# A change to a kernel

A Trainium2 kernel in raw Bass. Each change is traced through the code before it is run; then its result is given, and at the end why.

## The inputs

From the reference program:

~~~python
D_MODEL = 1024
BATCH = 1
SEQ = 512
DEPTH = 1
N_FOURIER_GROUPS = 4
FOURIER_GROUP_DIM = 128
FOURIER_WIDTH = N_FOURIER_GROUPS * FOURIER_GROUP_DIM
DIL_PATTERNS = ((128, 1), (512, 4), (2048, 16))
N_DIL_GROUPS = 3
HEADS_PER_DIL_GROUP = 4
DIL_HEAD_DIM = 64
DIL_HEADS = N_DIL_GROUPS * HEADS_PER_DIL_GROUP
DIL_WIDTH = DIL_HEADS * DIL_HEAD_DIM
DIL_OUT_WIDTH = HEADS_PER_DIL_GROUP * DIL_HEAD_DIM
MEM_LEN = 256
MEM_HEADS = 4
MEM_HEAD_DIM = 128
MEM_WIDTH = MEM_HEADS * MEM_HEAD_DIM
N_BRANCHES = 3
COL_A_END = FOURIER_WIDTH
COL_B_END = COL_A_END + 3 * DIL_WIDTH
COL_C_END = COL_B_END + MEM_WIDTH
COL_TOTAL = COL_C_END + N_BRANCHES * D_MODEL
REL_BUCKETS = 32
REL_MAX_DIST = 1024
PEER_HEADS = 8
PEER_KEYS = 128
PEER_EXPERTS = PEER_KEYS * PEER_KEYS
PEER_QUERY_DIM = 128
PEER_HALF = PEER_QUERY_DIM // 2
PEER_TOPK = 16
PEER_CHUNK = 128
ALPHA = (2.0 * DEPTH) ** 0.25
BETA = (8.0 * DEPTH) ** -0.25
LN_EPS = 1e-5
NEG_INF = -1e30
_drawn_inputs = setup_inputs
def setup_inputs(seed: int = 0) -> dict:
    key = jax.random.key(seed)
    ks = jax.random.split(key, 24)
    f32 = jnp.float32
    def nrm(k, shape, scale):
        return jax.random.normal(k, shape, f32) * scale
    return {
        "x": nrm(ks[0], (BATCH, SEQ, D_MODEL), 1.0),
        "mem": nrm(ks[1], (BATCH, MEM_LEN, D_MODEL), 1.0),
        "rel_bias": nrm(ks[2], (REL_BUCKETS, DIL_HEADS), 0.5),
        "ln0_g": 1.0 + nrm(ks[3], (D_MODEL,), 0.02),
        "ln0_b": nrm(ks[4], (D_MODEL,), 0.02),
        "w_in": nrm(ks[5], (DEPTH, D_MODEL, COL_TOTAL), D_MODEL ** -0.5),
        "b_in": nrm(ks[6], (DEPTH, COL_TOTAL), 0.02),
        "w_a": nrm(ks[7], (DEPTH, FOURIER_WIDTH, D_MODEL), FOURIER_WIDTH ** -0.5),
        "w_b": nrm(ks[8], (DEPTH, DIL_OUT_WIDTH, D_MODEL), DIL_OUT_WIDTH ** -0.5),
        "w_c": nrm(ks[9], (DEPTH, MEM_WIDTH, D_MODEL), MEM_WIDTH ** -0.5),
        "w_mem_kv": nrm(ks[10], (DEPTH, D_MODEL, 2 * MEM_WIDTH), D_MODEL ** -0.5),
        "w_o": nrm(ks[11], (DEPTH, D_MODEL, D_MODEL), BETA * D_MODEL ** -0.5),
        "ln1_g": 1.0 + nrm(ks[12], (DEPTH, D_MODEL), 0.02),
        "ln1_b": nrm(ks[13], (DEPTH, D_MODEL), 0.02),
        "w_pq": nrm(ks[14], (DEPTH, D_MODEL, PEER_HEADS * PEER_QUERY_DIM), D_MODEL ** -0.5),
        "sub_keys1": nrm(ks[15], (DEPTH, PEER_KEYS, PEER_HALF), PEER_HALF ** -0.5),
        "sub_keys2": nrm(ks[16], (DEPTH, PEER_KEYS, PEER_HALF), PEER_HALF ** -0.5),
        "u_tab": nrm(ks[17], (DEPTH, PEER_EXPERTS, D_MODEL), D_MODEL ** -0.5),
        "v_tab": nrm(ks[18], (DEPTH, PEER_EXPERTS, D_MODEL), BETA),
        "ln2_g": 1.0 + nrm(ks[19], (DEPTH, D_MODEL), 0.02),
        "ln2_b": nrm(ks[20], (DEPTH, D_MODEL), 0.02),
    }
def setup_inputs(seed=0):
    import zlib
    import numpy as np
    out = dict(_drawn_inputs(seed))
    spreads = {}
    factors = {'b_in': 3.191, 'ln2_g': 2.836, 'ln2_b': 2.949}
    for name, (base, spread) in spreads.items():
        noise = np.random.default_rng([zlib.crc32(name.encode()), seed]).standard_normal(out[name].shape)
        drawn = base * np.exp(spread * noise) if base else spread * noise
        out[name] = __import__('jax').numpy.asarray(drawn.astype(out[name].dtype))
    for name, factor in factors.items():
        out[name] = (out[name] * factor).astype(out[name].dtype)
    return out
~~~

## The kernel

This version passes the check below. Parts that the changes do not touch are left out, as marked.

~~~python
from contextlib import ExitStack
import math
import numpy as np
import concourse.bass as bass
from concourse import mybir
F32 = mybir.dt.float32
F32R = mybir.dt.float32r
F16 = mybir.dt.float16
U32 = mybir.dt.uint32
I32 = mybir.dt.int32
ALU = mybir.AluOpType
ACT = mybir.ActivationFunctionType
AX = mybir.AxisListType
P = 128
# ... lines 15 to 18 left out
GT = 2
GW = GT * P
# ... lines 21 to 28 left out
HD = 64
# ... lines 30 to 35 left out
ALPHA = 2.0 ** 0.25
EPS = 1e-5
RSQRT_GUESS = float(0x5F3759DF)
HEADS = 8
TOPK = 16
KEYS = 128
# ... lines 42 to 44 left out
GATHER = (0, 1)
DENSE = (2, 3)
DN = len(DENSE) * HEADS
GN = len(GATHER) * HEADS
STEPS = DN + GN
ROWS = 5
TAB_RING = 3
KEY_ROWS = KEYS
CHUNKS = 2
CW = KEYS // CHUNKS
BT = 8
BATCHES = GW // BT
LAG = TOPK + 9
PAIRS_IN = GN * TOPK + LAG
TOP_AT = 6
GATE_UP = 2.0 ** 15
# ... lines 61 to 70 stand in the diff
SPLIT = list(QK) + list(QC)
PAIRS = TILES * DIL_HEADS
BRANCH_ORDER = [(2 * jj + i, b) for jj in range(DK // 2) for b in range(3) for i in range(2)]
BRANCH_AT = {key: n for n, key in enumerate(BRANCH_ORDER)}
SIGS = 4
EARLY_GATES = 2
EARLY_NEXT = 8
def tail_pairs(n):
    if n < YO_UNITS:
        return max(0, YO_PAIRS * (n - FIRST_TOPS) // (YO_UNITS - 1 - FIRST_TOPS))
    return min(TAIL_PAIRS, YO_PAIRS + (n + 1 - YO_UNITS) // 2)
def chunk_pairs(c):
    return TAIL_PAIRS + TOP_PAIRS + REST_PAIRS + (X_PAIRS[0] + V_PAIRS[0] if c else 0)
def x_pairs(c, b):
    return chunk_pairs(c) + X_PAIRS[c] * b // BATCHES
def v_pairs(c, i):
    return x_pairs(c, BATCHES) + V_PAIRS[c] * i // CW
class Units:
    def __init__(self):
        self.index, self.bank, self.reader, self.ordinal, self.before = {}, {}, {}, {}, {}
        self.emptied = {"act": 0, "dve": 0}
        self.owner = [None] * BANKS
        self.turn = 0
    def add(self, key, reader, bank=None, width=1):
        if bank is None:
            bank, self.turn = self.turn, (self.turn + 1) % BANKS
        self.before[key] = {self.owner[b] for b in range(bank, bank + width)} - {None}
        for b in range(bank, bank + width):
            self.owner[b] = key
        self.index[key], self.bank[key], self.reader[key] = len(self.index), bank, reader
        self.emptied[reader] += 1
        self.ordinal[key] = self.emptied[reader]
# ... lines 103 to 114 left out
def query_units(g):
    out = [(("h1T", tile, q), "act") for tile in GROUPS[g] for q in range(2)]
    for n in range(HEADS):
# ... lines 118 to 120 left out
    return out + score_units(g, HEADS - 1)
def tail_units():
    first, second = gate_units(0), gate_units(1)
    return (first + out_units(0) + second[:EARLY_NEXT] + query_units(0) + second[EARLY_NEXT:] + out_units(1)
            + query_units(1))
def dense_units():
    out = []
    for e in range(CW):
# ... lines 129 to 136 stand in the diff
                out.append((("S", (c + 1) * CW + i), "act"))
    return out
def plan():
    u = Units()
    for m in range(2):
# ... lines 142 to 172 left out
    for i in range(PAIRS + 1):
        if i + 1 < PAIRS:
            u.add(("S0", i + 1), "act", bank=2 * ((i + 1) % 2), width=2)
        if i == PAIRS:
            for n, (key, reader) in enumerate(tail[:EARLY_GATES]):
                u.add(key, reader, bank=n)
        if i >= 1:
            u.add(("O", i - 1), "dve", bank=6 + i % 2)
        if i < PAIRS:
            u.add(("T0", i), "act", bank=4)
            u.add(("T1", i), "dve", bank=5)
# ... lines 184 to 195 stand in the diff
def chunk_of(key):
    what, g = key[0:2]
    if what == "h1T":
        return None
# ... lines 200 to 206 left out
def chunk_plan():
# ... lines 208 to 217 left out
    for key, _ in tail_units():
# ... lines 219 to 223 left out
    for i, (key, last) in enumerate(c):
        slot = i % RING if i < late else (i - late) % LATE_RING
        loads[slot] = loads.get(slot, 0) + 1
        out.append((key, last, slot, held.get(slot), 16 * loads[slot]))
        held[slot] = last
    return out, late
def build(nc, x, mem, rel_bias, ln0_g, ln0_b, w_in, b_in, w_a, w_b, w_c, w_mem_kv, w_o,
          ln1_g, ln1_b, w_pq, sub_keys1, sub_keys2, u_tab, v_tab, ln2_g, ln2_b,
# ... lines 232 to 237 stand in the diff
    units, (chunks, late) = plan(), chunk_plan()
    chunk_at = {c[0]: c for c in chunks}
    ctx = ExitStack()
    with ctx:
        def sb(name, shape, dt=F32):
            return ctx.enter_context(nc.sbuf_tensor(name, shape, dt))
        def sem(name):
            return ctx.enter_context(nc.semaphore(name))
# ... lines 246 to 255 left out
        def at(kb, size):
            return arena[:, kb * K:(kb + size) * K]
        h = at(0, 16).rearrange("p (r d) -> p r d", r=TILES)
        hT = at(16, 16).rearrange("p (k s) -> p k s", k=DK)
        gains = at(32, 8).rearrange("p (a d) -> p a d", a=2)
        slot01 = at(40, 16).rearrange("p (s k n) -> p s k n", s=2, k=DK)
        o_0 = at(56, 5).rearrange("p (k s) -> p k s", k=10)
        merged = at(66, 12).rearrange("p (k s) -> p k s", k=DK)
        sig = at(78, 6).rearrange("p (b s) -> p b s", b=SIGS)
        part = at(84, 3).rearrange("p (b s) -> p b s", b=2)
        qT = at(61, 3).rearrange("p (b s) -> p b s", b=2)
        scores = [at(170, 16).rearrange("p (s k) -> p s k", s=GN), at(88, 16).rearrange("p (s k) -> p s k", s=DN)]
        u_ring = at(104, 4 * ROWS).rearrange("p (j d) -> p j d", j=ROWS)
        v_ring = at(124, 4 * ROWS).rearrange("p (j d) -> p j d", j=ROWS)
        ut_ring = at(144, 4 * TAB_RING).rearrange("p (j k e) -> p j k e", j=TAB_RING, k=DK)
        vt_ring = at(156, 4 * TAB_RING).rearrange("p (j d) -> p j d", j=TAB_RING)
        acts = at(40, 64).rearrange("p (e t) -> p e t", e=CW)
# ... lines 273 to 281 stand in the diff
        kT = at(138, 4).rearrange("p (t s) -> p t s", t=4)
        vm = at(142, 4).rearrange("p (m n) -> p m n", m=2)
        v_sb = at(94, 12).rearrange("p (r n) -> p r n", r=TILES)
        B0 = DIL_HEADS * TABLES * P
        bias = arena[:, 66 * K:66 * K + B0].rearrange("p (h j m) -> p h j m", h=DIL_HEADS, j=TABLES)
        prob = at(84, 8).rearrange("p (b k) -> p b k", b=2)
        probT = at(178, 8).rearrange("p (b j q) -> p b j q", b=2, j=8)
        zaT = at(66, 8).rearrange("p (g s) -> p g s", g=4)
        pq = at(74, 16).rearrange("p (r g c) -> p r g c", r=TILES, g=4)
# ... lines 291 to 298 left out
        h_back = u_ring[:, 0:GT, :]
# ... lines 300 to 316 left out
        v12, i12 = sb("v12", [P, 2, TOPK]), sb("i12", [P, 2, TOPK], U32)
        best, pos = sb("best", [P, STEPS, TOPK]), sb("pos", [P, TOPK], U32)
        ab = sb("ab", [P, 2, TOPK], U32)
        iota_f, iota_u = sb("iota_f", [P, TOPK]), sb("iota_u", [P, TOPK], U32)
        iota_x = sb("iota_x", [P, KEYS, BT], F16)
        e12 = sb("e12", [P, 2, TOPK])
        keys_of = sb("keys_of", [P, 2, DN, TOPK])
        experts = sb("experts", [P, GN, TOPK], U32)
        neg_max = sb("neg_max", [P, STEPS])
        gate, gate_sum = sb("gate", [P, STEPS, TOPK]), sb("gate_sum", [P, STEPS])
        gate_inv = sb("gate_inv", [P, STEPS])
        dots, act, coef = sb("dots", [P, 2, TOPK]), sb("act", [P, 2, TOPK]), sb("coef", [P, 2, TOPK])
# ... lines 329 to 336 stand in the diff
        gain_in, ln2_in = sem("gain_in"), sem("ln2_in")
        onehot_in, mask_in, chan_in, fourier_in = sem("onehot_in"), sem("mask_in"), sem("chan_in"), sem("fourier_in")
        beta_out, beta_copied, bias_in = sem("beta_out"), sem("beta_copied"), sem("bias_in")
        ring_in = [sem(f"ring_in{j}") for j in range(RING)]
        full = sem("psum_full")
        emptied = {"act": sem("act_emptied"), "dve": sem("dve_emptied")}
        consts = sem("consts")
        split_ready = sem("split_ready")
        h0_ready, h1_ready = sem("h0_ready"), sem("h1_ready")
        nm_ready, exp_ready, prob_ready = sem("nm_ready"), sem("exp_ready"), sem("prob_ready")
        dve_step = sem("dve_step")
        u_landed = [sem(f"u_landed{j}") for j in range(ROWS)]
        v_landed = [sem(f"v_landed{j}") for j in range(ROWS)]
        u_used, v_used = sem("u_used"), sem("v_used")
        ut_landed = [sem(f"ut_landed{j}") for j in range(TAB_RING)]
        vt_landed = [sem(f"vt_landed{j}") for j in range(TAB_RING)]
        vt_used = sem("vt_used")
        expert_ready, best_ready, gate_ready = sem("expert_ready"), sem("best_ready"), sem("gate_ready")
# ... lines 355 to 361 stand in the diff
        def two_banks(key, lo, hi):
            b = units.bank[key]
            return ps[:, b:b + 2, :].rearrange("p a b -> p (a b)")[:, lo:hi]
        def wait_full(eng, key):
            eng.wait_ge(full, units.index[key] + 1)
        def wait_done(eng, key):
            eng.wait_ge(emptied[units.reader[key]], units.ordinal[key])
        def tokens(g):
            return slice(GROUPS[g][0] * P, GROUPS[g][0] * P + WIDTHS[g])
        def attended_of(r):
            return o[0] if r == 0 else o[1][:, :, (r - 1) * P:r * P]
        def query(g, n):
            return qT[:, (g * HEADS + n) % 2, 0:WIDTHS[g]]
# ... lines 375 to 388 left out
        def _(sp):
            row = lambda a: a.rearrange("(a n) -> a n", a=1).broadcast_to([P, D])
            sp.dma_start(mem_sb, mem[0].rearrange("(m p) d -> p m d", p=P)).then_inc(mem_in, 16)
            def load(i):
                key, _, slot, before, _ = chunks[i]
                what, n = key[0:2]
                if before is not None:
                    wait_full(sp, before)
# ... lines 397 to 402 left out
            for r in range(TILES):
                sp.dma_start(h[:, r, :], x_rows[r]).then_inc(x_in, 16)
            for i in range(1, 5):
                load(i)
            wait_full(sp, ("beta", 5))
            sp.dma_start(cos_t, c_cos.rearrange("(r p) s -> p r s", p=P)).then_inc(fourier_in, 16)
            sp.dma_start(sin_t, c_sin.rearrange("(r p) s -> p r s", p=P)).then_inc(fourier_in, 16)
            for i in range(5, 8):
                load(i)
            sp.wait_ge(beta_out, 16)
# ... lines 413 to 416 left out
            wait_full(sp, ("z", 2 * QK[-1] + 1))
            sp.wait_ge(beta_copied, 16)
# ... lines 419 to 424 left out
            wait_full(sp, ("Yo", 1, DK - 1, 2))
            def u_table(e):
                if e >= TAB_RING:
                    wait_full(sp, ("S", e - TAB_RING))
                sp.dma_start(ut_ring[:, e % TAB_RING], u_cols[e]).then_inc(ut_landed[e % TAB_RING], 16)
            def v_table(e):
                if e >= TAB_RING:
                    sp.wait_ge(vt_used, e - TAB_RING + 1)
                sp.dma_start(vt_ring[:, e % TAB_RING, :], v_tab[0, e * KEYS:(e + 1) * KEYS, :]
                             ).then_inc(vt_landed[e % TAB_RING], 16)
            for e in range(TAB_RING):
                u_table(e)
            sp.wait_ge(h1_ready, TILES)
            sp.dma_start(h_kept.rearrange("p (r d) -> p r d", r=GT), h[:, GT:TILES, :]).then_inc(h_out, 16)
# ... lines 439 to 452 stand in the diff
            for n, t in enumerate(GATHER):
                sp.wait_ge(out_ready, n + 1)
                sp.dma_start(out_rows[t], h[:, t, :]).then_inc(out_stored, 16)
            for n, t in enumerate(DENSE):
                sp.wait_ge(out_ready, GT + n + 1)
                sp.dma_start(out_rows[t], h_back[:, n, :]).then_inc(out_stored, 16)
            sp.wait_ge(out_stored, 16 * TILES)
        @block.gpsimd
        def _(pool):
# ... lines 462 to 464 left out
            nc.gpsimd.iota(iota_w, [[1, KEYS], [0, BT]], base=0, channel_multiplier=0).then_inc(consts, 1)
# ... lines 466 to 469 left out
            nc.gpsimd.tensor_copy(iota_x[:], iota_w).then_inc(consts, 1)
# ... lines 471 to 477 left out
            pool.dma_start(gains[:, 0, :], row(ln0_g).broadcast_to([P, D])).then_inc(gain_in, 16)
            pool.dma_start(gains[:, 1, :], row(ln0_b).broadcast_to([P, D])).then_inc(gain_in, 16)
            pool.dma_start(chan, c_chan).then_inc(chan_in, 16)
            v_lo = VV[0] * CHUNK
            pool.dma_start(v_bias, row(b_in[0, v_lo:v_lo + 768]).broadcast_to([P, 768])).then_inc(chan_in, 16)
# ... lines 483 to 485 left out
            pool.dma_start(gains[:, 0, :], row(ln1_g[0]).broadcast_to([P, D])).then_inc(gain_in, 16)
            pool.dma_start(gains[:, 1, :], row(ln1_b[0]).broadcast_to([P, D])).then_inc(gain_in, 16)
# ... lines 488 to 511 left out
        def _(pe):
# ... lines 513 to 519 left out
            def mm(dst, lhsT, rhs, start, stop):
                return nc.tensor.matmul(dst, lhsT, rhs, start=start, stop=stop, skip_group_check=True)
            def product(key, dst, pairs):
                begin(key)
                for n, (lhsT, rhs) in enumerate(pairs):
                    last = mm(dst, lhsT, rhs, n == 0, n == len(pairs) - 1)
                last.then_inc(full, 1)
            def transposes(key, srcs):
                begin(key)
                for n, src in enumerate(srcs):
                    last = nc.tensor.transpose(bank(key, n * P, (n + 1) * P), src, ident[:])
                last.then_inc(full, 1)
# ... lines 532 to 570 left out
            for r in range(TILES):
                for gg in range(2):
                    key = ("PQ", r, gg)
                    begin(key)
                    for g in range(2):
                        last = mm(bank(key, g * 256, (g + 1) * 256), zaT[:, 2 * gg + g, r * P:(r + 1) * P], chan,
                                  True, True)
                    last.then_inc(full, 1)
            wait_done(pe, ("PQ", TILES - 1, 1))
            pe.wait_ge(fourier_in, 32)
            for g in range(4):
                key = ("Y", g)
                begin(key)
                for lo, table, part_of in ((0, cos_t, pq[:, :, g, 0:P]), (EVEN, sin_t, pq[:, :, g, P:2 * P])):
                    for r in range(TILES):
                        last = mm(bank(key, lo, lo + table.shape[2]), part_of[:, r, :], table[:, r, :],
                                  r == 0, r == TILES - 1)
                last.then_inc(full, 1)
            def project_split(n):
                pe.wait_ge(split_ready, 2 * (1 + SPLIT.index(n // 2) + 1))
# ... lines 591 to 600 left out
            def raw_scores(i):
# ... lines 602 to 604 left out
                rows = slice(HD * (hd % 2), HD * (hd % 2) + HD)
                toks = slice(r * P, (r + 1) * P)
                mm(two_banks(key, 768, 1024), zT[:, 12 + hd, toks], kT[:, hd, :], True, True)
                mm(two_banks(key, 0, 512), zT[rows, hd // 2, toks], zT[rows, 6 + hd // 2, :], True, True)
                for g in (1, 2):
                    last = mm(two_banks(key, 384 + 128 * g, 512 + 128 * g), zT[rows, 2 * g + hd // 2, toks],
                              zT[rows, 6 + 2 * g + hd // 2, toks], True, True)
                last.then_inc(full, 1)
            def attended(i):
# ... lines 614 to 622 left out
                for m in range(2):
                    last = mm(bank(key, P, 2 * P), vm[:, m, hd * P:(hd + 1) * P], probT[:, i % 2, 6 + m, :],
                              m == 0, m == 1)
                last.then_inc(full, 1)
            def tail_unit(key):
# ... lines 628 to 657 left out
                elif what == "SC":
# ... lines 659 to 661 left out
                    for i, tile in enumerate(score_tiles(g)[half]):
                        r = tile - GROUPS[g][0]
                        last = mm(bank(key, i * 2 * KEYS, (i + 1) * 2 * KEYS), query(g, n)[:, r * P:(r + 1) * P],
                                  KK[:], True, True)
                    last.then_inc(full, 1)
# ... lines 667 to 692 left out
                        transposes((f"T{t}", i), [prob[:, i % 2, c * P:(c + 1) * P] for c in range(4 * t, 4 * t + 4)])
            wait_done(pe, ("O", PAIRS - 1))
            for key, _ in tail[EARLY_GATES:]:
                tail_unit(key)
            def table_dots(e):
# ... lines 698 to 716 stand in the diff
                        last = mm(y_ps[:, r, half * 512:(half + 1) * 512],
                                  acts[:, e % CW, r * P:(r + 1) * P],
                                  vt_ring[:, e % TAB_RING, half * 512:(half + 1) * 512], e == 0, e == KEYS - 1)
                last.then_inc(vt_used, 1)
            for e in range(CW):
                table_dots(e)
# ... lines 723 to 734 stand in the diff
                        table_dots((c + 1) * CW + i)
        @block.scalar
        def _(sca):
            done = emptied["act"]
            def take(key, dst, src, func=ACT.Copy, **kw):
                wait_full(sca, key)
                nc.scalar.activation(dst, src, func, **kw).then_inc(done, 1)
# ... lines 742 to 750 left out
            wait_done(sca, ("bT",))
            wait_done(sca, ("beta", 5))
# ... lines 753 to 760 left out
            def exps(i):
                sca.wait_ge(nm_ready, i + 1)
                if i >= 2:
                    wait_full(sca, ("T1", i - 2))
# ... lines 765 to 767 left out
                nc.scalar.activation(prob[:, i % 2, 768:1024], two_banks(key, 768, 1024), ACT.Exp, scale=SCALE_C,
                                     bias=nm[:, i % 2, 1:2], accum_out=sums[:, i % 2, 1:2]).then_inc(done, 1)
            exps(0)
            for i in range(PAIRS):
                if i + 1 < PAIRS:
                    exps(i + 1)
                if i >= 2:
                    wait_full(sca, ("O", i - 2))
                take(("T0", i), probT[:, i % 2, 0:4, :], quads(bank(("T0", i))))
            def tail_unit(key):
                what, g = key[0:2]
                if what == "G":
                    j, b = key[2:]
                    at_n = BRANCH_AT[j, b]
                    if at_n >= SIGS or g >= 1:
                        wait_done(sca, ("Yo", g - (at_n < SIGS)) + BRANCH_ORDER[at_n - SIGS])
# ... lines 784 to 788 left out
                elif what == "Q":
                    n = key[2]
                    if n >= 2:
                        wait_full(sca, score_units(g, n - 2)[-1][0])
                    elif g >= 1:
                        wait_full(sca, score_units(g - 1, HEADS - 2 + n)[-1][0])
# ... lines 795 to 802 left out
            def gates_of(s):
                sca.wait_ge(best_ready, s + 1)
                nc.scalar.activation(gate[:, s, :], best[:, s, :], ACT.Exp, bias=neg_max[:, s:s + 1],
                                     accum_out=gate_sum[:, s:s + 1]).then_inc(gate_ready, 1)
            def activate(s):
                sca.wait_ge(u_used, (s + 1) * TOPK)
                nc.scalar.activation(act[:, s % 2, :], dots[:, s % 2, :], ACT.Gelu).then_inc(act_ready, 1)
            def after_pairs(lo, hi):
                for p in range(lo, hi):
                    s, k = divmod(p, TOPK)
                    if k == TOPK - 1 and s < GN:
                        activate(s)
                    if k == TOP_AT and s + 2 < GN:
                        gates_of(s + 2)
            def table_acts(e):
# ... lines 818 to 823 stand in the diff
                    tail_unit(key)
                elif key[1] == 1:
                    if n == FIRST_TOPS:
                        for s in range(2):
                            gates_of(s)
                    if n >= FIRST_TOPS + 2:
                        after_pairs(tail_pairs(n - 3), tail_pairs(n - 2))
                    n += 1
            after_pairs(tail_pairs(n - 3), TAIL_PAIRS)
            top_pairs = lambda e: TAIL_PAIRS + min(TOP_PAIRS, e * TOP_PAIRS // 36)
            rest_pairs = lambda e: top_pairs(CW) + REST_PAIRS * max(0, e - 34) // (CW - 34)
            for e in range(CW):
                if e == EXP_AT:
                    sca.wait_ge(logits_ready, 1)
                    nc.scalar.activation(gate[:, GN:STEPS, :], gate[:, GN:STEPS, :], ACT.Exp).then_inc(exps_ready, 1)
                table_acts(e)
# ... lines 840 to 853 stand in the diff
            class Chain:
                def __init__(self, base):
                    self.base, self.n = base, 0
                def value(self):
                    return self.base + self.n
                def add(self, *ins):
                    for x in ins:
                        x.then_inc(dve_step, 1)
                        self.n += 1
                def wait(self):
                    dve.wait_ge(dve_step, self.value())
                def link(self, *ins):
                    self.add(*ins)
                    self.wait()
# ... lines 868 to 902 left out
            nc.vector.tensor_copy(KK[HD:P, P:2 * P], bank(("KK",), 0, P)[HD:P]).then_inc(done, 1)
            dve.wait_ge(mask_in, 16)
            for b in range(6):
# ... lines 906 to 908 left out
                nc.vector.scalar_tensor_tensor(out=beta[:, lo:hi], in0=bank(key, 0, hi - lo)[0:DIL_HEADS],
                                               scalar=1.0 / SCALE_B, in1=mask[:, lo:hi], op0=ALU.mult,
                                               op1=ALU.add).then_inc(done, 1)
# ... lines 912 to 914 left out
            def split_weights(n):
# ... lines 916 to 920 left out
                for i in range(2):
                    rows = slice(4 * i, 4 * i + 4)
# ... lines 923 to 926 left out
            for r in range(TILES):
                for gg in range(2):
                    key = ("PQ", r, gg)
                    wait_full(dve, key)
                    nc.vector.tensor_copy(pq[:, r, 2 * gg:2 * gg + 2, :], bank(key).rearrange("p (g c) -> p g c", g=2)
                                          ).then_inc(done, 1)
            dve.wait_ge(beta_out, 16)
            half = P // 2
            for g in range(4):
# ... lines 936 to 945 left out
                nc.vector.tensor_copy(tile_of(0)[:, 0:P:half], bank(key, ODD, EVEN)).then_inc(done, 1)
# ... lines 947 to 968 left out
            def normalise(i):
# ... lines 970 to 974 left out
                nc.vector.tensor_scalar(prob[:, i % 2, 768:1024], prob[:, i % 2, 768:1024], rinv[:, i % 2, 1:2],
                                        None, ALU.mult).then_inc(prob_ready, 1)
            def take_attended(i):
# ... lines 978 to 980 left out
                rows = slice(HD * (hd % 2), HD * (hd % 2) + HD)
                nc.vector.tensor_copy(attended_of(r)[rows, 4 + hd // 2, :], bank(key, 0, P)[rows])
                nc.vector.tensor_copy(attended_of(r)[:, 6 + hd, :], bank(key, P, 2 * P)).then_inc(done, 1)
# ... lines 984 to 986 left out
            for b in range(3):
                for r in range(TILES):
                    key = ("v", b, r)
                    wait_full(dve, key)
                    nc.vector.tensor_tensor(v_sb[:, r, b * CHUNK:(b + 1) * CHUNK], bank(key, 0, CHUNK),
                                            v_bias[:, b * CHUNK:(b + 1) * CHUNK], ALU.add).then_inc(done, 1)
                if b == 0:
                    normalise(0)
            for i in range(PAIRS + 1):
# ... lines 996 to 1001 left out
                if i < PAIRS:
# ... lines 1003 to 1005 left out
                    nc.vector.tensor_copy(probT[:, i % 2, 4:8, :], quads(bank(("T1", i)))).then_inc(done, 1)
            def tail_unit(key):
                what, g = key[0:2]
                wait_full(dve, key)
                if what == "Yo":
# ... lines 1011 to 1013 left out
                    into, gated = merged[:, j, 0:m], part[:, n % 2, 0:m]
                    if b == 0:
                        nc.vector.tensor_tensor(into, sig[:, n % SIGS, 0:m], bank(key, 0, m), ALU.mult
                                                ).then_inc(done, 1)
                    else:
                        c.link(nc.vector.tensor_tensor(gated, sig[:, n % SIGS, 0:m], bank(key, 0, m), ALU.mult))
                        wait_done(dve, ("Yo", g, j, b - 1))
                        nc.vector.tensor_tensor(into, into, gated, ALU.add).then_inc(done, 1)
                elif what == "WO":
# ... lines 1023 to 1025 left out
                    nc.vector.scalar_tensor_tensor(out=h[:, tile, cols], in0=h[:, tile, cols], scalar=ALPHA,
                                                   in1=bank(key, 0, CHUNK), op0=ALU.mult, op1=ALU.add
                                                   ).then_inc(done, 1)
                elif what == "ET":
# ... lines 1030 to 1035 left out
                    nc.vector.tensor_tensor(gateT[:, 1, cols], scaled[:, r, :], gateT[:, 0, cols], ALU.subtract
                                            ).then_inc(done, 1)
# ... lines 1038 to 1040 left out
            def top_halves(s):
                if s < GN:
                    wait_done(dve, ("SC", s // HEADS, s % HEADS, s // HEADS))
                else:
                    wait_done(dve, ("SC", 1, s % HEADS, 0))
                half = lambda t, x: t[:, x * KEYS:(x + 1) * KEYS]
                for r in range(2):
                    lo, hi = 8 * r, 8 * r + 8
                    src = score_of(s) if r == 0 else s12b
                    c.link(*[nc.vector.max(v12[:, x, lo:hi], half(src, x)) for x in range(2)])
                    c.add(*[nc.vector.max_index(i12[:, x, lo:hi], v12[:, x, lo:hi], half(src, x)) for x in range(2)])
                    if r == 0:
                        c.add(*[nc.vector.match_replace(half(s12b, x), v12[:, x, lo:hi], half(src, x), LOWEST)
                                for x in range(2)])
                    c.wait()
            def top_pairs(s):
                c.link(nc.vector.tensor_tensor(cand, v12[:, 0, :].unsqueeze(2).broadcast_to([P, TOPK, TOPK]),
                                               v12[:, 1, :].unsqueeze(1).broadcast_to([P, TOPK, TOPK]), ALU.add))
                flat = lambda t: t.rearrange("p a b -> p (a b)")
                for r in range(2):
                    lo, hi = 8 * r, 8 * r + 8
                    src = flat(cand if r == 0 else candb)
                    c.link(nc.vector.max(best[:, s, lo:hi], src))
                    c.add(nc.vector.max_index(pos[:, lo:hi], best[:, s, lo:hi], src))
                    if r == 0:
                        c.add(nc.vector.match_replace(flat(candb), best[:, s, lo:hi], src, LOWEST))
                    c.wait()
                if s < GN:
                    nc.vector.tensor_scalar(neg_max[:, s:s + 1], best[:, s, 0:1], -1.0, None, ALU.mult
                                            ).then_inc(best_ready, 1)
                c.link(nc.vector.tensor_scalar(ab[:, 0, :], pos[:], 4, None, ALU.logical_shift_right),
                       nc.vector.tensor_scalar(ab[:, 1, :], pos[:], TOPK - 1, None, ALU.bitwise_and))
                c.link(nc.vector.tensor_tensor(
                    pick.rearrange("p x k a -> p (x k) a"),
                    ab[:].rearrange("p x k -> p (x k)").unsqueeze(2).broadcast_to([P, 2 * TOPK, TOPK]),
                    iota_f[:].unsqueeze(1).broadcast_to([P, 2 * TOPK, TOPK]), ALU.is_equal))
                c.link(nc.vector.tensor_tensor(
                    pick, pick, i12[:].unsqueeze(2).broadcast_to([P, 2, TOPK, TOPK]), ALU.mult))
                if s >= GN:
                    c.add(nc.vector.tensor_reduce(keys_of[:, :, s - GN, :], pick, AX.X, ALU.add))
                else:
                    c.link(nc.vector.tensor_reduce(e12[:], pick, AX.X, ALU.add))
                    nc.vector.scalar_tensor_tensor(out=experts[:, s, :], in0=e12[:, 0, :], scalar=float(KEYS),
                                                   in1=e12[:, 1, :], op0=ALU.mult, op1=ALU.add
                                                   ).then_inc(expert_ready, 1)
            def logits():
                mine = slice(GN, STEPS)
                c.wait()
                nc.vector.tensor_tensor(gate[:, mine, :], best[:, mine, :],
                                        best[:, mine, 0:1].broadcast_to([P, DN, TOPK]), ALU.subtract
                                        ).then_inc(logits_ready, 1)
            def shares():
                mine = slice(GN, STEPS)
                dve.wait_ge(exps_ready, 1)
                c.link(nc.vector.tensor_reduce(gate_sum[:, mine], gate[:, mine, :], AX.X, ALU.add))
                c.link(nc.vector.reciprocal(gate_inv[:, mine], gate_sum[:, mine]))
# ... lines 1097 to 1119 stand in the diff
                    dve.wait_ge(act_ready, s - 1)
                dve.wait_ge(u_landed[n % ROWS], landed_at(n))
                row = u_ring[:, n % ROWS, :]
                nc.vector.tensor_tensor_reduce(row, row, h[:, GATHER[s // HEADS], :], 1.0, 0.0, ALU.mult, ALU.add,
                                               dots[:, s % 2, k:k + 1]).then_inc(u_used, 1)
            def coefficient(s):
                dve.wait_ge(gate_ready, s + 1)
                c.link(nc.vector.reciprocal(gate_inv[:, s:s + 1], gate_sum[:, s:s + 1]))
                dve.wait_ge(act_ready, s + 1)
                c.link(nc.vector.scalar_tensor_tensor(
                    out=coef[:, s % 2, :], in0=gate[:, s, :], scalar=gate_inv[:, s:s + 1],
                    in1=act[:, s % 2, :], op0=ALU.mult, op1=ALU.mult))
            def weigh(s, k):
# ... lines 1133 to 1136 left out
                if n % (HEADS * TOPK) == 0:
                    nc.vector.tensor_scalar(y_acc, row, by, None, ALU.mult).then_inc(v_used, 1)
# ... lines 1139 to 1142 left out
            def gathered_norm(i):
                t = GATHER[i]
                dve.wait_ge(v_used, (i + 1) * HEADS * TOPK)
                parts_of = h[:, t, :].rearrange("p (a b) -> p a b", a=DK)
                c.link(nc.vector.scalar_tensor_tensor(out=parts_of, in0=parts_of, scalar=ALPHA, in1=y_acc,
                                                      op0=ALU.mult, op1=ALU.add))
                layer_norm(h_tile, [t], c, ln2_in, 32, out_ready)
            def pairs(lo, hi):
                for p in range(lo, hi):
                    s, k = divmod(p, TOPK)
                    if s < GN:
                        dot(s, k)
                    n = p - LAG
                    if n == 0:
                        wait_full(dve, ("SC", 0, HEADS - 1, 0))
                    if n >= 0:
# ... lines 1159 to 1179 stand in the diff
            first_norm(0)
            for n, key in enumerate([key for key in dve_tail if key[1] == 1]):
                tail_unit(key)
                if FIRST_TOPS - 4 < n <= FIRST_TOPS:
                    half = n - (FIRST_TOPS - 3)
                    (top_pairs if half % 2 else top_halves)(half // 2)
                pairs(tail_pairs(n - 1) if n else 0, tail_pairs(n))
            first_norm(1)
            for i in range(DN):
                top_halves(GN + i)
                top_pairs(GN + i)
                pairs(TAIL_PAIRS + TOP_PAIRS * i // DN, TAIL_PAIRS + TOP_PAIRS * (i + 1) // DN)
            logits()
            at = TAIL_PAIRS + TOP_PAIRS
            pairs(at, chunk_pairs(0))
# ... lines 1195 to 1214 stand in the diff
    n = np.abs(rel)
    nf = np.maximum(n, 1).astype(np.float32)
    large = exact + (np.log(nf / exact) / np.float32(math.log(1024 / exact)) * (half - exact)).astype(np.int32)
    return np.where(rel > 0, half, 0) + np.where(n < exact, n, np.minimum(large, half - 1))
# ... lines 1219 to 1265 left out
~~~

## The check

Each version is built for the chip and then run in the instruction-level simulator with its race detector on. The run must end, and the outputs must be finite and agree with the reference within bounds. A version can fail by a data race, a semaphore race, a deadlock, NaN or inf, wrong values, a read of memory that it has not written, or a refusal by the build. The simulator fills memory that was never written with NaN and refuses most reads of bytes that still belong to an earlier tile. The race detector takes semaphore waits and drains, with what follows from them, as order. Queue order serves between TensorE's matmuls and transposes, except in the row-tile case below; on another engine it does not order a compute instruction's write after an earlier compute instruction's read, whatever the distance. It also counts as data races, when nothing orders them, two engines on one PSUM bank and 32-partition quadrant, reads included; two matmuls from different row tiles of one tiling mode into one bank and quadrant; and two Pool instructions in which different Q7 cores both read or both write the same 16 partitions, the cores being counted from each operand's start partition. A wait on an engine's compute instruction covers its earlier compute instructions. Most reads of SBUF or PSUM bytes last written under another tensor's name are refused, padding included.

## Change 1, to the kernel above

~~~diff
--- before.py
+++ after.py
@@ -61,10 +61,14 @@
 ACT_LAG = 2
 YO_PAIRS, TAIL_PAIRS = 36, 40
 TOP_PAIRS = 8
-REST_PAIRS = 42
-X_PAIRS = (4, 4)
-V_PAIRS = (118, PAIRS_IN - TAIL_PAIRS - TOP_PAIRS - REST_PAIRS - sum(X_PAIRS) - 118)
+REST_PAIRS = 34
+X_PAIRS = (4, 0)
+V_PAIRS = (108, PAIRS_IN - TAIL_PAIRS - TOP_PAIRS - REST_PAIRS - sum(X_PAIRS) - 108)
+KEPT = 2 * BT
+GRP = 8
+GATED_LAG = 4
 FIRST_TOPS = 6
+TOP_PAIR = {TOPK * (s - 2) + TOP_AT if s != HEADS - 1 else TOPK * (s - 2) - 4: s for s in range(2, GN)}
 YO_UNITS = 24
 HELD, EXP_AT = 48, 40
 ZA, QK, VV, QC, GA = range(0, 2), range(2, 8), range(8, 11), range(11, 13), range(13, 25)
@@ -129,8 +133,8 @@
         out.append((("S", e), "act"))
         if e == CW - 4:
             out += [(("ET", r), "dve") for r in range(GT)]
+    out += [(("X", b), "dve") for b in range(BATCHES)]
     for c in range(CHUNKS):
-        out += [(("X", c, b), "dve") for b in range(BATCHES)]
         for i in range(CW):
             out.append((("V", c * CW + i), None))
             if c + 1 < CHUNKS:
@@ -184,12 +188,11 @@
     u.turn = EARLY_GATES
     for key, reader in tail[EARLY_GATES:]:
         u.add(key, reader)
-    u.before["y"] = {u.owner[b] for b in range(2, 6)} - {None}
     for key, reader in dense_units():
         if key[0] == "S":
             u.add(key, reader, bank=key[1] % 2)
         elif key[0] == "X":
-            u.add(key, reader, bank=6 + key[2] % 2)
+            u.add(key, reader, bank=2 + 2 * (key[1] % 3), width=2)
         elif key[0] == "ET":
             u.add(key, reader, bank=6 + key[1])
     return u
@@ -232,6 +235,7 @@
           c_onehot, c_mask, c_chan, c_cos, c_sin, u_cols, out):
     beta_dram = nc.dram_tensor("beta_rows", [DIL_HEADS * TABLES, DELTAS], F32).ap()
     beta_copies = nc.dram_tensor("beta_copies", [DIL_HEADS * TABLES, P, DELTAS], F32).ap()
+    gates_kept = nc.dram_tensor("gates_kept", [GW // KEPT, P, CW, KEPT], F32).ap()
     h_kept = nc.dram_tensor("h_kept", [P, GT * D], F32).ap()
     tile_rows = lambda t: t[0].rearrange("(m r) d -> r m d", r=TILES)
     x_rows, out_rows = tile_rows(x), tile_rows(out)
@@ -273,9 +277,10 @@
         y_acc = hT[:, :, 0:P]
         onehots = arena[:, 8 * K:16 * K].bitcast(F16)
         hot2 = onehots[:, 0:2 * BT * KEYS].rearrange("p (b e t) -> p b e t", b=2, t=BT)
-        hot1 = onehots[:, 2 * BT * KEYS:2 * BT * KEYS + BT * CW].rearrange("p (e t) -> p e t", t=BT)
-        hot_at = 2 * BT * KEYS + BT * CW
-        hotg_0 = onehots[:, hot_at:hot_at + 2 * BT * CW].rearrange("p (i e t) -> p i e t", i=2, t=BT)
+        hotg = [t.rearrange("p (i e t) -> p i e t", i=2, t=BT)
+                for t in (onehots[:, 2 * BT * KEYS:4 * BT * KEYS], vt_ring[:, TAB_RING - 1, :].bitcast(F16))]
+        kept = at(170, 8).rearrange("p (j e t) -> p j e t", j=2, t=KEPT)
+        gates_back = [t.rearrange("p (q e t) -> p q e t", e=GRP, t=KEPT) for t in (at(8, 8), at(170, 8))]
         slot23 = at(162, 16).rearrange("p (s k n) -> p s k n", s=2, k=DK)
         o_1 = at(146, 15).rearrange("p (k s) -> p k s", k=10)
         zT = at(106, 32).rearrange("p (t s) -> p t s", t=16)
@@ -329,8 +334,7 @@
         keyT = sb("keyT", [P, 2, GW], F16)
         gateT = at(168, 2).bitcast(F16)[:, 0:2 * GW].rearrange("p (i t) -> p i t", i=2)
         scaled = early[:, 256:512].rearrange("p (i t) -> p i t", i=2)
-        hotg_1 = sb("hotg_1", [P, 2, CW, BT], F16)
-        hotg = [hotg_0, hotg_1[:]]
+        hot1 = sb("hot1", [P, KEYS, BT], F16)
         ps = ctx.enter_context(nc.psum_tensor("ps", [P, BANKS, 512], F32))
         y_ps = ps[:, 2:6, :].rearrange("p (r a) b -> p r (a b)", r=GT)
         x_in, mem_in, small_in = sem("x_in"), sem("mem_in"), sem("small_in")
@@ -355,7 +359,9 @@
         logits_ready, exps_ready = sem("logits_ready"), sem("exps_ready")
         shares_ready, hot_ready = sem("shares_ready"), sem("hot_ready")
         act_ready = sem("act_ready")
-        h_out, h_in = sem("h_out"), sem("h_in")
+        spilled, gates_out = sem("spilled"), [sem(f"gates_out{j}") for j in range(2)]
+        gates_landed, regated = [sem(f"gates_landed{j}") for j in range(2)], sem("regated")
+        h_out, h_in, h_scaled = sem("h_out"), sem("h_in"), sem("h_scaled")
         out_ready, out_stored = sem("out_ready"), sem("out_stored")
         def bank(key, lo=0, hi=512):
             return ps[:, units.bank[key], lo:hi]
@@ -439,14 +445,31 @@
             sp.dma_start(gains[:, 0, :], row(ln2_g[0])).then_inc(ln2_in, 16)
             sp.dma_start(gains[:, 1, :], row(ln2_b[0])).then_inc(ln2_in, 16)
             wait_full(sp, ("Q", 1, HEADS - 1))
-            for e in range(TAB_RING):
+            for e in range(TAB_RING - 1):
                 v_table(e)
             for e in range(TAB_RING, CW + TAB_RING):
                 u_table(e)
+            for q in range(GW // KEPT):
+                sp.wait_ge(spilled, (q + 1) * KEPT // BT)
+                sp.dma_start(gates_kept[q], kept[:, q % 2]).then_inc(gates_out[q % 2], 16)
+            wait_full(sp, ("X", BATCHES - 1))
+            v_table(TAB_RING - 1)
+            def gates_in(j):
+                if j >= 2:
+                    sp.wait_ge(regated, j - 1)
+                sp.dma_start(gates_back[j % 2].rearrange("p q e t -> p q (e t)"),
+                             gates_kept[:, :, j * GRP:(j + 1) * GRP, :].rearrange("q p e t -> p q (e t)")
+                             ).then_inc(gates_landed[j % 2], 16)
+            for j in range(2):
+                sp.wait_ge(gates_out[j], 16 * (GW // KEPT // 2))
             for e in range(TAB_RING, KEYS):
                 v_table(e)
                 if CW + e < KEYS:
                     u_table(CW + e)
+                if e < 2 + TAB_RING:
+                    gates_in(e - TAB_RING)
+                elif e % GRP == GRP - 1 and 2 * GRP < e < CW + 2:
+                    gates_in(e // GRP)
             sp.wait_ge(u_used, GN * TOPK)
             sp.wait_ge(h_out, 16)
             sp.dma_start(h_back, h_kept.rearrange("p (r d) -> p r d", r=GT)).then_inc(h_in, 16)
@@ -698,19 +721,23 @@
                 key = ("S", e)
                 pe.wait_ge(ut_landed[e % TAB_RING], 16 * (e // TAB_RING + 1))
                 product(key, bank(key, 0, GW), [(ut_ring[:, e % TAB_RING, k, :], hT[:, k, GW:2 * GW]) for k in range(DK)])
-            def scatter(c, b):
-                key = ("X", c, b)
-                n = c * BATCHES + b
-                pe.wait_ge(hot_ready, n + 1)
+            def scatter(b):
+                key = ("X", b)
+                pe.wait_ge(hot_ready, b + 1)
                 begin(key)
+                if b >= 3:
+                    pe.wait_ge(spilled, b - 2)
                 for t in range(BT):
+                    into = ps[:, units.bank[key] + t // 4, t % 4:4 * KEYS:4]
                     for i in range(2):
-                        last = mm(bank(key)[:, t:BT * CW:BT], hot2[:, n % 2, :, t], hotg[n % 2][:, i, :, t],
-                                  i == 0, i == 1)
+                        last = mm(into, hot2[:, b % 2, :, t], hotg[b % 2][:, i, :, t], i == 0, i == 1)
                 last.then_inc(full, 1)
             def table_sums(e):
-                if e % CW == 0:
-                    wait_done(pe, ("X", e // CW, BATCHES - 1))
+                if e == 0:
+                    wait_done(pe, ("X", BATCHES - 1))
+                    pe.wait_ge(spilled, BATCHES)
+                if e >= CW and e % GRP == 0:
+                    pe.wait_ge(regated, (e - CW) // GRP + 1)
                 pe.wait_ge(vt_landed[e % TAB_RING], 16 * (e // TAB_RING + 1))
                 for r in range(GT):
                     for half in range(2):
@@ -723,12 +750,9 @@
                 if e == CW - 4:
                     for r in range(GT):
                         tail_unit(("ET", r))
+            for b in range(BATCHES):
+                scatter(b)
             for c in range(CHUNKS):
-                for b in range(BATCHES):
-                    scatter(c, b)
-                if c == 0:
-                    for key in sorted(units.before["y"], key=lambda k: units.index[k]):
-                        wait_done(pe, key)
                 for i in range(CW):
                     table_sums(c * CW + i)
                     if c + 1 < CHUNKS:
@@ -818,6 +842,15 @@
                 if e >= CW:
                     sca.wait_ge(vt_used, e - CW + 1)
                 take(("S", e), acts[:, e % CW, :], bank(("S", e), 0, GW), ACT.Gelu)
+            def spill(b):
+                key, (q, i) = ("X", b), divmod(b, KEPT // BT)
+                wait_done(sca, key)
+                if q >= 2:
+                    sca.wait_ge(gates_out[q % 2], 16 * (q // 2))
+                bk = units.bank[key]
+                nc.scalar.activation(kept[:, q % 2, :, i * BT:(i + 1) * BT].rearrange("p e (k t) -> p k e t", k=2),
+                                     ps[:, bk:bk + 2, 4 * CW:8 * CW].rearrange("p k (e t) -> p k e t", t=4),
+                                     ACT.Copy).then_inc(spilled, 1)
             tail, n = tail_units(), 0
             for key, reader in tail:
                 if reader == "act":
@@ -840,14 +873,17 @@
                 after_pairs(top_pairs(e), top_pairs(e + 1))
                 after_pairs(rest_pairs(e), rest_pairs(e + 1))
             after_pairs(rest_pairs(CW), chunk_pairs(0))
+            for b in range(BATCHES):
+                spill(b)
+                after_pairs(x_pairs(0, b), x_pairs(0, b + 1))
             for c in range(CHUNKS):
-                for b in range(BATCHES):
-                    after_pairs(x_pairs(c, b), x_pairs(c, b + 1))
                 for i in range(CW):
                     if c + 1 < CHUNKS:
                         table_acts((c + 1) * CW + i)
                     after_pairs(v_pairs(c, max(0, i - ACT_LAG)), v_pairs(c, max(0, i + 1 - ACT_LAG)))
                 after_pairs(v_pairs(c, CW - ACT_LAG), v_pairs(c, CW))
+            sca.wait_ge(h_in, 16)
+            nc.scalar.activation(h_back, h_back, ACT.Copy, scale=ALPHA).then_inc(h_scaled, 1)
         @block.vector
         def _(dve):
             done = emptied["dve"]
@@ -1097,23 +1133,21 @@
                 nc.vector.tensor_tensor(gate[:, mine, :], gate[:, mine, :],
                                         gate_inv[:, mine].unsqueeze(2).broadcast_to([P, DN, TOPK]), ALU.mult
                                         ).then_inc(shares_ready, 1)
-            def one_hots(k, b):
-                n = k * BATCHES + b
-                if n >= 2:
-                    wait_full(dve, ("X", (n - 2) // BATCHES, (n - 2) % BATCHES))
-                elif n == 0:
+            def one_hots(b):
+                if b >= 2:
+                    wait_full(dve, ("X", b - 2))
+                elif b == 0:
                     wait_done(dve, ("ET", GT - 1))
                     dve.wait_ge(h_out, 16)
-                if n >= 1:
-                    dve.wait_ge(hot_ready, n)
+                if b >= 1:
+                    dve.wait_ge(hot_ready, b)
                 toks = slice(b * BT, (b + 1) * BT)
-                rows = slice(k * CW, (k + 1) * CW)
-                wide = lambda t, m: t[:, toks].unsqueeze(1).broadcast_to([P, m, BT])
-                c.link(nc.vector.tensor_tensor(hot1, iota_x[:, rows, :], wide(keyT[:, 0, :], CW), ALU.is_equal))
-                nc.vector.tensor_tensor(hot2[:, n % 2], iota_x[:], wide(keyT[:, 1, :], KEYS), ALU.is_equal)
+                wide = lambda t: t[:, toks].unsqueeze(1).broadcast_to([P, KEYS, BT])
+                c.link(nc.vector.tensor_tensor(hot1[:], iota_x[:], wide(keyT[:, 0, :]), ALU.is_equal))
+                nc.vector.tensor_tensor(hot2[:, b % 2], iota_x[:], wide(keyT[:, 1, :]), ALU.is_equal)
                 nc.vector.tensor_tensor(
-                    hotg[n % 2], hot1.unsqueeze(1).broadcast_to([P, 2, CW, BT]),
-                    gateT[:, :, toks].unsqueeze(2).broadcast_to([P, 2, CW, BT]), ALU.mult).then_inc(hot_ready, 1)
+                    hotg[b % 2], hot1[:].unsqueeze(1).broadcast_to([P, 2, KEYS, BT]),
+                    gateT[:, :, toks].unsqueeze(2).broadcast_to([P, 2, KEYS, BT]), ALU.mult).then_inc(hot_ready, 1)
             def dot(s, k):
                 n = s * TOPK + k
                 if k == 0 and s >= 2:
@@ -1159,21 +1193,25 @@
                         if n % TOPK == 0:
                             coefficient(n // TOPK)
                         weigh(*divmod(n, TOPK))
-                    if s + 2 < GN:
-                        if k == TOP_AT:
-                            top_halves(s + 2)
-                            top_pairs(s + 2)
+                    if p in TOP_PAIR:
+                        top_halves(TOP_PAIR[p])
+                        top_pairs(TOP_PAIR[p])
                     if n + 1 == HEADS * TOPK:
                         gathered_norm(0)
-            def take_spread(k, b):
-                key = ("X", k, b)
+            def take_spread(b):
+                key = ("X", b)
                 wait_full(dve, key)
                 if b == 0:
-                    wait_done(dve, ("S", k * CW + CW - 1))
-                mine = acts[:, :, b * BT:(b + 1) * BT]
-                nc.vector.scalar_tensor_tensor(out=mine, in0=bank(key).rearrange("p (e t) -> p e t", t=BT),
-                                               scalar=1.0 / GATE_UP, in1=mine, op0=ALU.mult, op1=ALU.mult
-                                        ).then_inc(done, 1)
+                    wait_done(dve, ("S", CW - 1))
+                mine = acts[:, :, b * BT:(b + 1) * BT].rearrange("p e (k t) -> p k e t", k=2)
+                bk = units.bank[key]
+                nc.vector.tensor_tensor(mine, ps[:, bk:bk + 2, 0:4 * CW].rearrange("p k (e t) -> p k e t", t=4),
+                                        mine, ALU.mult).then_inc(done, 1)
+            def regate(j):
+                wait_done(dve, ("S", CW + (j + 1) * GRP - 1))
+                dve.wait_ge(gates_landed[j % 2], 16 * (j // 2 + 1))
+                mine = acts[:, j * GRP:(j + 1) * GRP, :].rearrange("p e (q t) -> p q e t", t=KEPT)
+                nc.vector.tensor_tensor(mine, mine, gates_back[j % 2], ALU.mult).then_inc(regated, 1)
             dve_tail = [key for key, reader in tail_units() if reader == "dve"]
             for key in [key for key in dve_tail if key[1] == 0]:
                 tail_unit(key)
@@ -1195,20 +1233,24 @@
             shares()
             for r in range(GT):
                 tail_unit(("ET", r))
-            for k in range(CHUNKS):
-                one_hots(k, 0)
-                for b in range(BATCHES):
-                    if b + 1 < BATCHES:
-                        one_hots(k, b + 1)
-                    take_spread(k, b)
-                    pairs(x_pairs(k, b), x_pairs(k, b + 1))
-                pairs(v_pairs(k, 0), v_pairs(k, CW))
+            one_hots(0)
+            for b in range(BATCHES):
+                if b + 1 < BATCHES:
+                    one_hots(b + 1)
+                take_spread(b)
+                pairs(x_pairs(0, b), x_pairs(0, b + 1))
+            for i in range(CW + GATED_LAG):
+                if i < CW:
+                    pairs(v_pairs(0, i), v_pairs(0, i + 1))
+                if i >= GRP - 1 + GATED_LAG and (i - GATED_LAG) % GRP == GRP - 1:
+                    regate((i - GATED_LAG) // GRP)
+            pairs(v_pairs(1, 0), v_pairs(1, CW))
             gathered_norm(1)
             dve.wait_ge(vt_used, KEYS)
-            dve.wait_ge(h_in, 16)
+            dve.wait_ge(h_scaled, 1)
             for r in range(GT):
-                c.link(nc.vector.scalar_tensor_tensor(out=h_back[:, r, :], in0=h_back[:, r, :], scalar=ALPHA,
-                                                      in1=y_ps[:, r, :], op0=ALU.mult, op1=ALU.add))
+                c.link(nc.vector.scalar_tensor_tensor(out=h_back[:, r, :], in0=y_ps[:, r, :], scalar=1.0 / GATE_UP,
+                                                      in1=h_back[:, r, :], op0=ALU.mult, op1=ALU.add))
             layer_norm(lambda r: h_back[:, r - GT, :], list(DENSE), c, ln2_in, 32, out_ready)
 def t5_bucket(rel):
     half, exact = BUCKETS // 2, BUCKETS // 4
~~~

### Trace

1. The diff, hunk by hunk.
 - Constants: `REST_PAIRS` 34, `X_PAIRS` (4, 0), `V_PAIRS` (108, rest); new `KEPT` 16, `GRP` 8, `GATED_LAG` 4, `TOP_PAIR`.
 - `dense_units`: one run of X units, keyed `("X", b)`.
 - `plan`: X takes two banks at `2 + 2 * (b % 3)`; the `"y"` entry goes.
 - DRAM `gates_kept` [16, 128, 64, 16].
 - Arena views: `hotg` (KB 12-16 and `vt_ring` slot 2), `kept` at 170, `gates_back` at 8 and 170.
 - `hot1` becomes its own tensor, `hotg_1` goes.
 - Semaphores `spilled`, `gates_out`, `gates_landed`, `regated`, `h_scaled`.
 - SP: late `v_table(2)`, gate stores, `gates_in`.
 - PE: `scatter` over 128 keys, waits on `spilled` and `regated`.
 - ACT: `spill`, scaling of `h_back`.
 - DVE: `one_hots`, `TOP_PAIR`, `take_spread`, `regate`, the final sum.

2. Pair counts. `PAIRS_IN` = 256 + 25 = 281. `V_PAIRS[1]` = 281 - 40 - 8 - 34 - 4 - 108 = 87. `chunk_pairs(0)` = 82, `x_pairs(0, 32)` = 86, `chunk_pairs(1)` = 194, and 194 + 0 + 87 = 281. DVE and ACT cover the same range.

3. Does `kept` at KB 170-178 overwrite live scores? `scores[0]` is at(170, 16) with 1 KB a slot, so `kept` covers slots 0 to 7. `TOP_PAIR` gives s=6 at pair 70 and s=7 at 16*5-4 = 76, both below 82; s=8 comes at 102 and has slot 8 at KB 178. `spill(0)` waits for `("X", 0)` done, which DVE increments after pair 81. `top_halves` ends in `c.wait()`. Closed, with the `score_of` line left out.

4. Is `gates_of(7)` still matched? ACT reaches it at p=86 with `best_ready` >= 8, and DVE increments that at p=76. The order stays s=6, s=7, s=8.

5. X in PSUM. Batches 0, 1, 2 take banks 2-3, 4-5, 6-7. `into` is bank + t//4, columns t%4 in steps of 4 up to 512: 128 columns within one bank. Each two-matmul group closes before the next `first_mm`. That flag clears bits, not data, as the Trainium skill's PSUM page states, so finished columns stay. `take_spread` reads columns 0:256 (keys 0-63) and `spill` reads 256:512 (keys 64-127), in matching (e, t) order.

6. Can ACT, DVE and PE meet in a bank? `spill(b)` has `wait_done(sca, key)`, so it follows DVE's read. `scatter(3)` reuses banks 2-3 after `begin` and `pe.wait_ge(spilled, 1)`; `scatter(31)` waits for 29. `table_sums(0)` waits for X 31 done and `spilled` 32 before y uses banks 2-5, which replaces the removed waits. ET in banks 6 and 7 becomes an owner ahead of X 2. Closed.

7. One-hots. `hotg[0]` is 2048 fp16 and `hotg[1]` is 4 KB as fp16, also 2048 = 2*128*8. `hot1` is 2048 bytes and replaces the 2048 of `hotg_1`, so space is unchanged. Overwriting `hot1` for b follows `dve.wait_ge(hot_ready, b)`; the `hot2`/`hotg` pair follows `wait_full` on X b-2. SP writes `vt_ring` slot 2 only after `wait_full(sp, ("X", BATCHES - 1))`.

8. Gate stores. q=0 needs `spilled` 2, q=15 needs 32. ACT refills half q%2 after `gates_out[q % 2]` >= 16*(q//2): q=2 waits for 16, q=14 for 112. At each wait no newer store is outstanding on that semaphore. Each semaphore ends at 128, which SP awaits before any `gates_in`, so the DRAM reads and the reuse of KB 170 are ordered. KB 8-16 is free because X 31 is full and `h_out` was awaited.

9. The shapes of the store: `kept[:, q % 2]` is [128, 64, 16] and `gates_kept[q]` is [128, 64, 16]. Equal.

10. The shapes of the load. The destination is `gates_back[j % 2].rearrange("p q e t -> p q (e t)")`. The view is [128, 16, 8, 16], so the operand is [128, 16, 128]. The source is `gates_kept[:, :, j * GRP:(j + 1) * GRP, :].rearrange("q p e t -> q p (e t)")`. The slice is [16, 128, 8, 16] and only e and t are merged, so the operand is [16, 128, 128]. Is there a permutation elsewhere? Neither string moves p ahead of q, and nothing follows the second one. The two shapes differ in their first two dims, although both hold 262,144 elements.

11. What follows? Other transfers line up dim by dim: `mem[0].rearrange("(m p) d -> p m d", p=P)`, `c_cos.rearrange("(r p) s -> p r s", p=P)`, and `h_kept.rearrange("p (r d) -> p r d", r=GT)`, the last of which would be needless if equal counts were enough. That points to a shape comparison when the DMA is built. The Trainium skill does not say whether one exists. If it were absent, destination run (p=1, q=0), linear run 16, would receive source run 16, that is q=0, p=16; gates of the wrong key and tokens would multiply `acts`, and half of the dense experts would be wrong. So this operand fails either way.

12. `regate` schedule. `regate(0)` runs at i=11 and waits for S 71; `regate(7)` at i=67 waits for S 127. SP calls `gates_in` at e=3, 4, then 23, 31, ..., 63 for j=2 to 7, with `regated` >= j-1. At e=23 SP waits for `regate(0)`, for which u tables up to 89 are already issued. PE at e=64+8j waits for j+1, and S is finished before chunk 1. No cycle shows.

13. `acts` reuse. ACT writes slot e%64 after `vt_used` >= e-63; `regate(j)` follows S 64+8j+7, and PE reads after `regated`. Closed.

14. Scaling. `take_spread` and the spilled gates both keep the factor 2^15, and the final op has `scalar=1.0 / GATE_UP` on `y_ps` alone, with ALPHA applied by ACT to `h_back`. ACT waits for `h_in`, DVE for `h_scaled`. Only one input of that op is in PSUM. Consistent.

15. Weighing. The schedule, banks and buffers hold. The certain fault is the load in `gates_in`: a [128, 16, 128] destination against a [16, 128, 128] source. It is met while the kernel is built if operand shapes are compared, which the kernel's own matching of every other visible DMA suggests. The second possibility is finite wrong values from the permuted gates. A build refusal is forecast, with wrong values close behind.

Verdict before the run: the build refuses it (chance of passing: 5 in 100).

### Result

The version passed the check. It also gave the right result on a Trainium2 chip.

## Why change 1 passed

A near version failed with a semaphore race:

~~~text
SemaphoreRace: Activation (I-8450) waits for semaphore $155 gates_out >= 16, which can be met by SP (I-363) (incremented it to 16) and also by SP (I-365) (incremented it to 32): on hardware the wait may pass after either.
~~~

From that version to this one:

~~~diff
--- before.py
+++ after.py
@@ -69,4 +69,5 @@
 GATED_LAG = 4
 FIRST_TOPS = 6
+TOP_PAIR = {TOPK * (s - 2) + TOP_AT if s != HEADS - 1 else TOPK * (s - 2) - 4: s for s in range(2, GN)}
 YO_UNITS = 24
 HELD, EXP_AT = 48, 40
@@ -359,5 +360,5 @@
         shares_ready, hot_ready = sem("shares_ready"), sem("hot_ready")
         act_ready = sem("act_ready")
-        spilled, gates_out = sem("spilled"), sem("gates_out")
+        spilled, gates_out = sem("spilled"), [sem(f"gates_out{j}") for j in range(2)]
         gates_landed, regated = [sem(f"gates_landed{j}") for j in range(2)], sem("regated")
         h_out, h_in, h_scaled = sem("h_out"), sem("h_in"), sem("h_scaled")
@@ -451,5 +452,5 @@
             for q in range(GW // KEPT):
                 sp.wait_ge(spilled, (q + 1) * KEPT // BT)
-                sp.dma_start(gates_kept[q], kept[:, q % 2]).then_inc(gates_out, 16)
+                sp.dma_start(gates_kept[q], kept[:, q % 2]).then_inc(gates_out[q % 2], 16)
             wait_full(sp, ("X", BATCHES - 1))
             v_table(TAB_RING - 1)
@@ -460,5 +461,6 @@
                              gates_kept[:, :, j * GRP:(j + 1) * GRP, :].rearrange("q p e t -> p q (e t)")
                              ).then_inc(gates_landed[j % 2], 16)
-            sp.wait_ge(gates_out, 16 * (GW // KEPT))
+            for j in range(2):
+                sp.wait_ge(gates_out[j], 16 * (GW // KEPT // 2))
             for e in range(TAB_RING, KEYS):
                 v_table(e)
@@ -845,5 +847,5 @@
                 wait_done(sca, key)
                 if q >= 2:
-                    sca.wait_ge(gates_out, 16 * (q - 1))
+                    sca.wait_ge(gates_out[q % 2], 16 * (q // 2))
                 bk = units.bank[key]
                 nc.scalar.activation(kept[:, q % 2, :, i * BT:(i + 1) * BT].rearrange("p e (k t) -> p k e t", k=2),
@@ -1192,8 +1194,7 @@
                             coefficient(n // TOPK)
                         weigh(*divmod(n, TOPK))
-                    if s + 2 < GN:
-                        if k == TOP_AT:
-                            top_halves(s + 2)
-                            top_pairs(s + 2)
+                    if p in TOP_PAIR:
+                        top_halves(TOP_PAIR[p])
+                        top_pairs(TOP_PAIR[p])
                     if n + 1 == HEADS * TOPK:
                         gathered_norm(0)
~~~

The place most easily broken is the reuse of `kept`: ACT refills half `q % 2` while SP's stores may be in flight. In the near version all stores incremented one `gates_out`, and ACT waited for `16 * (q - 1)`. At q=2 that is 16. ACT's fourth spill has already let SP issue the store of q=1, so stores 0 and 1 can both be outstanding. The message names two SP increments, to 16 and to 32; they are likely those two stores. The Trainium skill's DMA page gives the chip side: engines finish independently, so two DMAs sharing a semaphore can fill a count before the first has landed.

Here `gates_out[q % 2]` with `16 * (q // 2)` leaves one candidate. Store 2 needs `spilled` 6, which ACT reaches only past its wait for store 0. The rule comes from the message and that page.

The near diff also moves s=7 from pair 86 to 76. `x_pairs(0, BATCHES)` is 86, so the old place came after the spills had overwritten score slot 7 (KB 177, inside `kept`). No message shows that second fault; what it would have given is not run. `TOP_PAIR` closes it here. The load in `gates_in` is `"q p e t -> p q (e t)"`, so both sides are [128, 16, 128].

The trace in hindsight. Step 10 went wrong. It quoted the source as `"q p e t -> q p (e t)"`; the printed line is `gates_kept[:, :, j * GRP:(j + 1) * GRP, :].rearrange("q p e t -> p q (e t)")`. The permutation it found missing is in the string, so the source is [128, 16, 128] and matches the destination. Copying the line exactly would have shown this. Step 11 then built a refusal and a wrong-values fallback on the misquote, and step 15 called it certain; both fall.

Step 12 says u tables up to 89 are issued when SP waits at e=23. `u_table(CW + e)` has reached 87; S 71 is still covered, so its conclusion stands.

Steps 3, 4 and 8 close the real risks: the scores under `kept`, the order of `gates_of(7)`, and one outstanding store per semaphore.

To carry over. When DMAs from a two-slot buffer are in flight together and a wait counts only one of them, check that each slot has its own semaphore, and that every late reader of the bytes beneath the buffer comes before its first write. A claimed shape mismatch should be rechecked against the exact printed pattern of both operands.
